# A change to a kernel

A Trainium2 kernel in Tile. Each change is traced through the code before it is run; then its result is given, and at the end why.

## The inputs

From the reference program:

~~~python
D_MODEL = 1024
BATCH = 1
SEQ = 512
DEPTH = 2
HEAD_DIM = 64
D_FF = 2816
ROPE_THETA = 10000.0
NORM_EPS = 1e-6
NEG_INF = -1e30
A_HEADS = 4
A_VDIM = 2 * HEAD_DIM
A_OUT = A_HEADS * A_VDIM
A_QBLOCK = 128
A_SIZES = (2 * A_HEADS * HEAD_DIM, 2 * A_HEADS * HEAD_DIM, A_OUT)
A_COLS = sum(A_SIZES)
B_HEADS = 8
B_DIM = B_HEADS * HEAD_DIM
B_W_RANK = 64
B_A_RANK = 64
B_G_RANK = 128
B_GN_EPS = 64e-5
B_SIZES = (B_DIM, B_DIM, B_DIM, B_W_RANK, B_A_RANK, B_G_RANK)
B_COLS = sum(B_SIZES)
AB_COLS = A_COLS + B_COLS
C_HEADS = 8
C_KV_GROUPS = 2
C_HPG = C_HEADS // C_KV_GROUPS
C_OUT = C_HEADS * HEAD_DIM
C_KVW = C_KV_GROUPS * HEAD_DIM
CMP_BLOCK = 32
CMP_STRIDE = 16
CMP_HIDDEN = 256
SLC_BLOCK = 64
N_SELECT = 16
WINDOW = 512
C_QBLOCK = 64
FORCE_BONUS = 1e4
C_SIZES = (C_OUT, C_KVW, C_KVW, C_KVW, C_KVW, C_KVW, C_KVW, 3 * C_HEADS)
C_COLS = sum(C_SIZES)
D_HEADS = 4
D_QK = 64
D_V = 128
D_OUT = D_HEADS * D_V
D_CHUNK = 64
D_CONV = 4
D_COLS = sum(D_SIZES)
~~~

The reference program's inputs, by name, type and shape:

~~~text
x: float32 [1, 512, 1024]
ffa_norm: float32 [2, 1024]
ffa_gate: float32 [2, 1024, 2816]
ffa_up: float32 [2, 1024, 2816]
ffa_down: float32 [2, 2816, 1024]
mix_norm: float32 [2, 1024]
ffb_norm: float32 [2, 1024]
ffb_gate: float32 [2, 1024, 2816]
ffb_up: float32 [2, 1024, 2816]
ffb_down: float32 [2, 2816, 1024]
ab_w_in: float32 [1, 1024, 3328]
ab_w_out: float32 [1, 1024, 1024]
diff_lam: float32 [1, 4, 64]
diff_subln: float32 [1, 128]
rwkv_mu: float32 [1, 1792]
rwkv_w0: float32 [1, 512]
rwkv_w2: float32 [1, 64, 512]
rwkv_a0: float32 [1, 512]
rwkv_a2: float32 [1, 64, 512]
rwkv_g2: float32 [1, 128, 512]
rwkv_kk: float32 [1, 512]
rwkv_ka: float32 [1, 512]
rwkv_rk: float32 [1, 8, 64]
rwkv_lnw: float32 [1, 512]
rwkv_lnb: float32 [1, 512]
cd_w_in: float32 [1, 1024, 2848]
cd_w_out: float32 [1, 1024, 1024]
nsa_pe_k: float32 [1, 32, 64]
nsa_w1_k: float32 [1, 2048, 256]
nsa_w2_k: float32 [1, 256, 64]
nsa_pe_v: float32 [1, 32, 64]
nsa_w1_v: float32 [1, 2048, 256]
nsa_w2_v: float32 [1, 256, 64]
mlstm_conv_w: float32 [1, 4, 512]
mlstm_conv_b: float32 [1, 512]
mlstm_ig_b: float32 [1, 4]
mlstm_fg_b: float32 [1, 4]
mlstm_norm: float32 [1, 512]
final_norm: float32 [1024]
~~~

## The kernel

This version passes the check below. Parts that the changes do not touch are left out, as marked.

~~~python
import math
from contextlib import ExitStack, contextmanager, nullcontext
import numpy as np
import concourse.bass as bass
import concourse.tile as tile
from concourse import mybir
F32 = mybir.dt.float32
FR = mybir.dt.float32r
BF = mybir.dt.bfloat16
AF = mybir.ActivationFunctionType
ALU = mybir.AluOpType
AX = mybir.AxisListType
P = 128
T = 512
NT = T // P
D = 1024
KD = D // P
DFF = 2816
NF = DFF // P
HF = NF // 2
EPS = 1e-6
NEG = -1e30
LC = 64
NCH = T // LC
EH = math.exp(-0.5)
N_CMP = 31
LEVELS = (2, 4, 8, 16)
def _rope(pos):
    inv = (10000.0 ** (-np.arange(0, 64, 2, dtype=np.float32) / 64)).astype(np.float32)
    ang = np.asarray(pos, np.float32)[:, None] * inv[None, :]
    ang = np.concatenate([ang, ang], axis=-1).astype(np.float32)
    sgn = np.concatenate([-np.ones(32, np.float32), np.ones(32, np.float32)])
    cos, sin = np.cos(ang).T, np.sin(ang).T
    return np.tile(cos, (2, 1)), np.tile(sin, (2, 1)), np.tile(sin * sgn[:, None], (2, 1))
def _pack(parts):
    cols, at = [], {}
    n = 0
    for name, a in parts:
        a = np.asarray(a, np.float32).reshape(P, -1)
        at[name] = (n, a.shape[1])
        n += a.shape[1]
        cols.append(a)
    return np.ascontiguousarray(np.concatenate(cols, axis=1)), at
def _constants():
    p = np.arange(P)
    c128 = np.arange(P)
    s, t = (p % LC)[:, None], np.arange(LC)[None, :]
    main = [
        ("ident", np.eye(P)),
        ("ones", np.ones((P, P))),
        ("causal", np.where(c128[None, :] <= p[:, None], 0.0, NEG)),
        ("causal_t", np.where(p[:, None] <= c128[None, :], 0.0, NEG)),
    ]
    cos, sin, sins = _rope(np.arange(T))
    rope = [("cos", cos), ("sin", sins)]
    rwkv = [
        ("blk", (p[:, None] // LC == c128[None, :] // LC)),
        ("score", np.concatenate([s < t, s <= t], axis=1)),
        ("x1", (t % 2 == 1) & (s == t - 1)),
        ("eye2", s == t),
        ("lev", np.stack([(t // b % 2 == 1) & (s // b == t // b - 1) for b in LEVELS], axis=1)),
        ("reset", np.tile((np.arange(T) % LC != 0), (P, 1))),
    ]
    end = 16 * np.arange(N_CMP) + 31
    ccos, csin, _ = _rope(end)
    tok = np.arange(NT)[None, :, None] * P + p[:, None, None]
    valid = np.zeros((P, NT, 32), bool)
    valid[:, :, :N_CMP] = end[None, None, :] <= tok
    nsa = [
        ("ccos", np.concatenate([ccos, np.zeros((P, 1))], axis=1)),
        ("csin", np.concatenate([csin, np.zeros((P, 1))], axis=1)),
        ("cadd", np.where(valid, 0.0, NEG)),
        ("cmul", valid),
    ]
    return {"main": _pack(main), "rope": _pack(rope), "rwkv": _pack(rwkv), "nsa": _pack(nsa)}
CONST = _constants()
HALF = (slice(0, 64), slice(64, 128))
LAM0 = 0.8 - 0.6 * math.exp(-0.3 * 0)
H64 = lambda ap: ap.rearrange("p (c t) -> p c t", t=LC)
BUFS = {
    "": {"raw": 3, "wsp": 3, "tmp": 3},
    "ffn": {"xi": NT, "xn": 2, "g": 2, "u": 2, "hhi": HF, "hlo": HF},
    "m0": {"rkv": 4, "wag": 2, "tr": 4, "pc": 2, "AR": 2, "Sr0": 2, "Sr1": 2, "X": 3, "Y": 2, "w1": 2, "S": 7, "Sq": 2,
           "bonus": 1, "dq": 1, "dk": 1, "sm_m": 4, "sm_e": 2, "smT": 1, "z": 4, "ss": 2, "junk": 1},
    "m1": {"mqk": 4, "og": 4, "pair": 2, "mz": 3, "pe": 2, "pe_raw": 2, "nqs": 2, "nk": 2, "nkl": 2, "nv": 2, "ce": 2, "cst": 2, "nz": 3, "ethi": 2,
           "etlo": 2, "sm_m": 2, "sm_e": 5, "mvt": 1, "junk": 2},
}
BANKS = {"mm": 2, "s": 2, "t": 2, "ov": 1, "ms": 1}
TURNS = ("mm", "s", "t", "ov", "mm", "s", "t", "ms")
STREAMS0 = {"mm": "mm", "pi": "s", "s": "t", "pc": "ov", "py": "ms", "aux": "ms"}
STREAMS1 = {"aux": "ms", **{n: n for n in BANKS}}
AHEAD = {"inv": 200, "chain": 700}
AHEAD1 = {"k": 20, "comp": 100, "head": 50}
ORDER0 = [("in", 0), ("prep", 0), ("in", 1), ("inv", 0), ("din", 0), ("in", 2), ("chain", 0), ("inv", 1), ("attn", 0),
          ("chain", 1), ("in", 3), ("inv", 2), ("chain", 2), ("din", 1), ("out", 0), ("attn", 1), ("din", 2), ("attn", 2),
          ("din", 3), ("inv", 3), ("attn", 3), ("out", 1), ("out", 2), ("chain", 3), ("out", 3)]
ORDER1 = [("v", 0), ("kvc", 0), ("k", 0), ("q", 0), ("q", 1), ("comp", 0), ("gates", 0), ("v", 1), ("q", 2),
          ("q", 3), ("og", 0), ("k", 1), ("nsa", 3), ("qk", 0), ("qk", 1), ("qk", 2), ("nsa", 2), ("og", 1), ("og", 2),
          ("qk", 3), ("og", 3), ("act", 0), ("val", 0), ("head", 0), ("nsa", 1), ("val", 1), ("head", 1), ("nsa", 0), ("val", 2),
          ("head", 2), ("val", 3), ("head", 3), ("outc", 0), ("outm", 0)]
OUT_LAST = ORDER1[-1][0]
SCALE_DVE = ((1, 1), (3, 1))
class Trunk:
    def __init__(self, ctx, tc, a):
        self.tc, self.nc, self.a = tc, tc.nc, a
        nc = self.nc
        pool = lambda name, bufs, **kw: ctx.enter_context(tc.tile_pool(name=name, bufs=bufs, **kw))
        self.cp = pool("cp", 1)
        self.xp = pool("xp", KD)
        self.xwp = pool("xwp", KD)
        self.raw = pool("raw", BUFS[""]["raw"])
        self.wsp = pool("wsp", BUFS[""]["wsp"])
        self.tmp = pool("tmp", BUFS[""]["tmp"])
        self.ps = pool("ps", 1, space=bass.MemoryType.PSUM)
        self.x, self.vecs = [None] * KD, {}
        self.xw = [None] * KD
        self.rstd = None
        self.table, self.looked_up = None, []
        self.norm_next = True
        arr, at = CONST["main"]
        main = self.cp.tile([P, arr.shape[1]], F32, name="c_main")
        self.main = lambda name: main[:, at[name][0]:at[name][0] + P]
        self.ident, self.ones, self.causal_t = self.main("ident"), self.main("ones"), self.main("causal_t")
        self.load_main = lambda c0, c1: nc.sync.dma_start(main[:, c0:c1], a["c_main"][:, c0:c1])
        self.eps = self.cp.tile([P, 1], F32, name="eps")
        nc.vector.memset(self.eps, EPS)
        self.identb = self.cp.tile([P, P], BF, name="identb")
        self.causal = self.cp.tile([P, 2 * P], BF, name="causal")
    @contextmanager
    def phase(self, name, streams):
        with self.tc.tile_pool(name=name, bufs=1, reuse_waits="tile") as pool:
            self.pool, self.streams, self.turn, self.bufs = pool, streams, 0, BUFS[name]
            yield pool
    def psum(self, stream="mm"):
        if isinstance(self.streams, dict):
            tag = self.streams[stream]
        elif stream == "aux":
            tag = TURNS[-1]
        else:
            tag = self.streams[self.turn % len(self.streams)]
            self.turn += 1
        return self.ps.tile([P, T], F32, name="ps", tag="ps_" + tag, bufs=BANKS[tag])
    def temp(self):
        return self.tmp.tile([P, T], F32, name="t", tag="t")
    def tile(self, name, shape=(P, T), dt=F32):
        return self.pool.tile(list(shape), dt, name=name, bufs=self.bufs.get(name, 1))
    def behind(self, ins, before):
        for b in before:
            self.tc.add_manual_dep(ins.ins, b.ins.name, mybir.DependencyInfo(
                mybir.DependencyClass.NoSync, mybir.DependencyReason.DATA), reason="table")
        return ins
    def act(self, *args, **kw):
        ins = self.nc.scalar.activation(*args, **kw)
        if self.table is not None:
            self.behind(ins, [self.table])
        self.looked_up.append(ins)
    def use_table(self, name):
        load = self.nc.scalar.preload_act_table_set(name)
        self.table = self.behind(load, self.looked_up)
        self.looked_up = []
    def log_exp_table(self):
        self.use_table("natural_log_exp_and_others")
    def load_const(self, pool, name):
        arr, at = CONST[name]
        t = pool.tile([P, arr.shape[1]], F32, name=f"c_{name}")
        self.nc.sync.dma_start(t, self.a[f"c_{name}"])
        return {k: t[:, o:o + n] for k, (o, n) in at.items()}, at
    def load_vectors(self, rows, dma):
        nc = self.nc
        total = sum(n for _, _, n in rows)
        vr = self.tile("vr", (total, P))
# ... lines 172 to 177 left out
        vecs = self.cp.tile([P, total], F32, name="vecs_" + rows[0][0])
# ... lines 179 to 202 left out
    def vec(self, name, i):
        return self.vecs[name][:, i:i + 1]
    def mm3(self, out, w, x, start, stop):
        mm = self.nc.tensor.matmul
        mm(out, w[0], x[0], start=start, stop=False)
        mm(out, w[0], x[1], start=False, stop=False)
        mm(out, w[1], x[0], start=False, stop=stop)
    def weights(self, srcs, shape):
        nc = self.nc
        n = shape[0] * shape[1]
        view = lambda t: t[:, :n].rearrange("p (k c) -> p k c", k=shape[0])
        raw = self.raw.tile([P, D], F32, name="wraw")
# ... lines 215 to 219 left out
        hi = self.wsp.tile([P, D], FR, name="whi")
        lo = self.wsp.tile([P, D], FR, name="wlo")
# ... lines 222 to 224 left out
    def column_weights(self, w, *cols):
        if len(cols) == 1 and isinstance(cols[0], int):
            cols = ((0, cols[0], P),)
        return self.weights([(o, w[:, c:c + n].rearrange("(k p) c -> p k c", p=P)) for o, c, n in cols], (KD, P))
    def split_x(self, src, k, scale=None):
        nc = self.nc
        hi = self.xwp.tile([P, T], FR, name="xhi", tag="xhi")
        lo = self.xwp.tile([P, T], FR, name="xlo", tag="xlo")
        if scale is None:
            nc.scalar.activation(hi, src, AF.Copy)
            nc.vector.tensor_sub(lo, src, hi.bitcast(F32))
        else:
            nc.scalar.activation(hi, src, AF.Copy, scale=scale)
            nc.vector.scalar_tensor_tensor(lo, src, scale, hi.bitcast(F32), op0=ALU.mult, op1=ALU.subtract)
        return hi, lo
    def set_x(self, k, xt, norm=None):
        nc = self.nc
        self.x[k], self.norm_next = xt, norm is not None
        if norm is not None:
            self.xw[k] = self.split_x(xt, k, norm(k))
        self.add_square(k)
        if k == KD - 1 and norm is not None:
            self.set_rstd()
    def add_square(self, k):
        nc = self.nc
        sq = self.temp()
        nc.scalar.activation(sq, self.x[k], AF.Square)
        if k == 0:
            self.acc = sq
        else:
            (nc.gpsimd if self.norm_next else nc.vector).tensor_add(self.acc, self.acc, sq)
    def set_rstd(self):
        nc = self.nc
        p = self.psum("aux")
        with self.tc.high_priority(-20):
            nc.tensor.matmul(p, self.ones, self.acc, start=True, stop=True)
        s = self.temp()
        self.act(s, p, AF.Sqrt, bias=self.eps, scale=1.0 / D)
        self.rstd = self.cp.tile([P, T], F32, name="rstd")
        nc.vector.reciprocal(self.rstd, s)
    def load_x(self, norm, first=()):
        nc, a = self.nc, self.a
        self.load_main(0, P)
        xs = [self.tile("xi", (P, D)) for t in range(NT)]
# ... lines 269 to 276 left out
        def keep(k):
            self.x[k] = self.xp.tile([P, T], F32, name="x")
            nc.scalar.activation(self.x[k], ps[k], AF.Copy)
# ... lines 280 to 287 left out
    def after_load(self):
        nc = self.nc
        self.load_main(P, 4 * P)
        for k in range(KD):
            self.add_square(k)
        self.set_rstd()
        nc.vector.tensor_copy(self.identb, self.ident)
        nc.vector.memset(self.causal[:, :P], 0.0)
        nc.vector.tensor_copy(self.causal[:, P:], self.main("causal"))
        self.late_vectors()
    def ffn(self, wg, wu, wd, norm, load=None, out=None):
        nc = self.nc
        with self.phase("ffn", TURNS if load is None else TURNS[:-1]):
            if load is not None:
                self.load_x(load, (wg, wu))
            for half in range(2):
                hs = []
                for i in range(HF):
# ... lines 306 to 315 left out
                    g = self.tile("g")
                    nc.vector.tensor_mul(g, pg, self.rstd)
                    self.act(g, g, AF.Silu)
                    u = self.tile("u")
                    nc.vector.tensor_mul(u, pu, self.rstd)
                    nc.vector.tensor_mul(u, u, g)
                    hi, lo = self.tile("hhi", dt=FR), self.tile("hlo", dt=FR)
# ... lines 323 to 345 left out
    def project(self, *cols):
        w = self.column_weights(self.w_in, *cols)
        p = self.psum("mm")
        for k in range(KD):
            self.mm3(p, (w[0][:, k], w[1][:, k]), self.xw[k], k == 0, k == KD - 1)
        return p
    def scaled(self, name, *cols, scale=None):
        p = self.project(*cols)
        t = self.tile(name) if name else self.temp()
        if scale is None:
            self.nc.vector.tensor_mul(t, p, self.rstd)
        else:
            self.nc.vector.scalar_tensor_tensor(t, p, scale, self.rstd, op0=ALU.mult, op1=ALU.mult)
        return t
    def out_project(self, w, rows, outs, last, norm, ring=None):
        nc = self.nc
        os_, ws = [], []
        if ring:
            ohi, olo = [self.tile(ring, (P, 2, T), FR).rearrange("p a t -> p (a t)") for _ in range(2)]
        else:
            ohi = self.wsp.tile([P, D], FR, name="whi")
            olo = self.wsp.tile([P, D], FR, name="wlo")
# ... lines 368 to 401 left out
    def rope(self, t, out):
        nc = self.nc
        sw = self.temp()
        for b in range(4):
            nc.sync.dma_start(sw[b * 32:b * 32 + 32, :], t[(b ^ 1) * 32:(b ^ 1) * 32 + 32, :])
        nc.vector.tensor_mul(sw, sw, self.trig["sin"])
        nc.vector.tensor_mul(out, t, self.trig["cos"])
        nc.vector.tensor_add(out, out, sw)
        return out
    def to_tokens(self, t, out, stream, rows=P):
        nc = self.nc
        p = self.psum(stream)
        for i in range(NT):
            nc.tensor.transpose(p[:, i * rows:(i + 1) * rows], t[:rows, i * P:(i + 1) * P], self.ident[:rows, :rows])
        nc.scalar.activation(out, p[:, :NT * rows].rearrange("p (a b) -> p a b", b=rows), AF.Copy)
        return out
    def to_columns(self, toks, stream):
        p = self.psum(stream)
        for i, t in enumerate(toks):
            self.nc.tensor.transpose(p[:, i * P:(i + 1) * P], t, self.ident)
        return p
    def softmax_rows(self, score, G, i, z):
# ... lines 424 to 426 left out
        if i < 2:
            nc.tensor.matmul(s[:, :G * n], self.identb, self.causal[:, None, 2 * P - n:].to_broadcast([P, G, n]),
                             start=True, stop=False)
            for j in range(G):
                score(s[:, j * n:(j + 1) * n], j, False, j == G - 1)
        else:
            score(s[:, :n], 0, True, False)
            nc.tensor.matmul(s[:, i * P:n], self.identb, self.causal[:, P:], start=False, stop=True)
        m = self.tile("sm_m", (P, 4))
        nc.vector.tensor_reduce(m[:, :G], s[:, :G * n].rearrange("p (h t) -> p h t", t=n), AX.X, ALU.max, negate=True)
        e = self.tile("sm_e")
        for j in range(G):
            self.act(e[:, j * n:(j + 1) * n], s[:, j * n:(j + 1) * n], AF.Exp, bias=m[:, j:j + 1], accum_out=z[:, j:j + 1])
        return e
    def transpose_rows(self, e, n, stream):
        nc = self.nc
        p = self.psum(stream)
        for j in range(n):
            nc.tensor.transpose(p[:, j * P:(j + 1) * P], e[:, j * P:(j + 1) * P], self.ident)
        t = self.tile("smT", (P, NT, P))
        nc.vector.tensor_copy(t[:, :n, :].rearrange("p a b -> p (a b)"), p[:, :n * P])
        return t
    def mix0(self, norm):
        a = self.a
        self.w_in, w_out = a["ab_w_in"][0], a["ab_w_out"][0]
        with self.phase("m0", STREAMS0):
# ... lines 453 to 456 left out
            self.dkl = [self.tile("dkl", (P, 2, T), FR)]
            for t in self.dkl:
                for c in range(2):
                    self.nc.gpsimd.memset(t[HALF[1 - c], c, :].bitcast(F32), 0.0)
            low = self.rwkv_low()
            for step, i in ORDER0:
# ... lines 463 to 483 left out
    def shifted(self, c0, row, name):
        nc = self.nc
        p = self.project(c0)
        pr = self.tile("pr", (P, T + 1))
        nc.vector.memset(pr[:, 0:1], 0.0)
        nc.vector.tensor_mul(pr[:, 1:], p, self.rstd)
        t = self.temp()
        nc.scalar.activation(t, pr[:, :T], AF.Copy, scale=self.vec("mu", row))
        out = self.tile(name)
        nc.vector.scalar_tensor_tensor(out, pr[:, 1:], self.mu1[:, row:row + 1], t, op0=ALU.mult, op1=ALU.add)
        return out
    def rwkv_low(self):
        nc = self.nc
        self.mu1 = self.tile("mu1", (P, 14))
        nc.vector.tensor_scalar(self.mu1, self.vecs["mu"], -1.0, 1.0, op0=ALU.mult, op1=ALU.add)
        self.gneps = self.tile("gneps", (P, 2))
        nc.vector.memset(self.gneps[:, 0:1], 64e-5)
        nc.vector.memset(self.gneps[:, 1:2], 1e-12)
        wa = self.shifted(6 * T, 12, "wa")
        gl = self.shifted(6 * T + P, 13, "gl")
        self.act(wa[:64, :], wa[:64, :], AF.Tanh)
        self.act(gl, gl, AF.Sigmoid)
        return wa, gl
    def rwkv_in(self, hp):
        return {"in": [self.shifted((3 + i) * T + hp * P, 4 * i + hp, "rkv") for i in range(3)]}
    def rwkv_prep(self, hp, R, low):
        nc = self.nc
        mm = nc.tensor.matmul
# ... lines 512 to 515 left out
        wag = R["wag"] = self.tile("wag", (P, 2, P))
# ... lines 517 to 519 left out
        p = self.psum("pi")
        mm(p, wag[:64, 0, :], wa[:64, :], start=True, stop=True)
        sig = self.tile("tr")
        self.act(sig, p, AF.Sigmoid, bias=self.vec("w0", hp))
        p = self.psum("pi")
        mm(p, wag[64:, 0, :], wa[64:, :], start=True, stop=True)
        av = self.tile("tr")
        self.act(av, p, AF.Sigmoid, bias=self.vec("a0", hp))
        yield
        self.log_exp_table()
        s = self.tile("tr")
        nc.vector.tensor_tensor_scan(s, K0["reset"], sig, 0.0, ALU.mult, ALU.add)
        end = H64(s)[:, :, LC - 1:LC]
        pc = R["pc"] = self.tile("pc", (P, NCH))
        self.act(pc, end.rearrange("p c o -> p (c o)"), AF.Exp, scale=-EH)
        d = self.tile("tr")
        nc.vector.tensor_sub(H64(d), H64(s), end.to_broadcast([P, NCH, LC]))
        AR = R["AR"] = self.tile("AR", (P, NCH, P))
        BK = R["BK"] = self.tile("BK", (P, NCH, P))
# ... lines 539 to 543 left out
        sq = s
        nc.scalar.activation(sq, k, AF.Square, scale=self.vec("kk", hp))
        p = self.psum("pi")
        mm(p, K0["blk"], sq, start=True, stop=True)
        yield
        self.act(sq, p, AF.Ln, bias=self.gneps[:, 1:2])
# ... lines 550 to 552 left out
        nc.vector.tensor_mul(sq, sq, av)
        for j, h in enumerate(HALF):
            nc.vector.tensor_mul(BK[h, :, 64 * j:64 * j + 64], H64(sq)[h], H64(d)[h])
        nc.vector.tensor_scalar(av, av, 1.0, self.vec("ka", hp), op0=ALU.subtract, op1=ALU.mult)
        nc.vector.scalar_tensor_tensor(k, av, 1.0, k, op0=ALU.add, op1=ALU.mult)
        for j, h in enumerate(HALF):
            nc.vector.tensor_mul(BK[h, :, 64 - 64 * j:128 - 64 * j], H64(k)[h], H64(d)[h])
        yield
        nc.vector.scalar_tensor_tensor(r, r, self.vec("rk", hp), k, op0=ALU.mult, op1=ALU.mult)
        p = self.psum("pi")
        mm(p, K0["blk"], r, start=True, stop=True)
        bonus = R["bonus"] = self.tile("bonus")
        nc.vector.tensor_mul(bonus, p, v)
    def rwkv_inverse(self, R):
        nc = self.nc
        mm = nc.tensor.matmul
        K0 = self.k0
        AR, BK = R["AR"], R["BK"]
# ... lines 571 to 574 left out
        for j in range(2):
            Sa.append(self.tile(f"Sa{j}", square))
            Sr.append(self.tile(f"Sr{j}", square))
        for q in range(2):
            ps = [self.psum("pi") for _ in HALF]
            for c in range(4):
                for p, h in zip(ps, HALF):
                    mm(p[:, c * P:(c + 1) * P], BK[h, 4 * q + c, :], AR[h, 4 * q + c, :], start=True, stop=True)
            for j, p in enumerate(ps):
                for i, t in enumerate((Sa[j], Sr[j])):
# ... lines 585 to 587 left out
        A, X, Y = [self.tile(n, square) for n in "AXY"]
        for j, h in enumerate(HALF):
            nc.vector.transpose(flat(A)[h], flat(Sa[j])[h])
            nc.vector.tensor_mul(X[h], Sa[j][h], bc(K0["x1"])[h])
        nc.vector.tensor_add(X, X, bc(K0["eye2"]))
        nc.vector.transpose(flat(Y), flat(X))
        def products(lhs, rhs):
            p = self.psum("pi")
            for c in range(NCH):
                for h in HALF:
                    mm(p[h, c * LC:(c + 1) * LC], lhs[h, c, :], rhs[h, c, :], start=True, stop=True)
            return H64(p)
        for li in range(len(LEVELS)):
            yield
            p = products(A, X)
            W = self.tile("W", square)
            nc.vector.tensor_mul(W, p, bc(K0["lev"][:, li * LC:(li + 1) * LC]))
            p = products(Y, W)
            X2, Y2 = self.tile("X", square), self.tile("Y", square)
            nc.vector.tensor_add(X2, X, p)
            nc.vector.transpose(flat(Y2), flat(X2))
            X, Y = X2, Y2
# ... lines 610 to 612 left out
        Q = self.tile("W", square)[:, :, :32]
        p = self.psum("pi")
        for c in range(NCH):
            for j in range(2):
                mm(p[hi[j], c * 32:(c + 1) * 32], Sa[j][lo[j], c, 32:], Y[lo[j], c, :32], start=True, stop=True)
        nc.vector.tensor_copy(Q[hi[0]], half(p, hi[0]))
        nc.scalar.activation(Q[hi[1]], half(p, hi[1]), AF.Copy)
        p = self.psum("pi")
        for c in range(NCH):
            for j in range(2):
                mm(p[lo[j], c * 32:(c + 1) * 32], Q[hi[j], c, :], X[hi[j], c, 32:], start=True, stop=True)
        nc.vector.tensor_copy(X[lo[0], :, 32:], half(p, lo[0]))
        nc.scalar.activation(X[lo[1], :, 32:], half(p, lo[1]), AF.Copy)
        R["X"] = X
    def rwkv_chain(self, hp, R, low):
        nc = self.nc
        mm = nc.tensor.matmul
# ... lines 630 to 633 left out
        BT = self.tile("BT", (P, NCH, P))
# ... lines 635 to 639 left out
        UV = self.tile("UV", (P, NCH, P))
        vs = self.tile("BV").rearrange("p (m o t) -> p m o t", o=2, t=LC)
# ... lines 642 to 653 left out
        for c in range(NCH):
            for j, h in enumerate(HALF):
                kr = HALF[1 - j]
                mm(p[h, c * LC:(c + 1) * LC], Sa[j][kr, c, :], UV[kr, c, 64 * j:64 * j + 64], start=True, stop=True)
        BV = self.tile("BV")
        nc.scalar.activation(BV, p, AF.Copy)
        S, Ss = None, []
        for c in range(NCH):
            w1 = BV[:, c * LC:(c + 1) * LC]
            if S is not None:
                pw = self.psum("pc")
                for j, h in enumerate(HALF):
                    mm(pw[h, :64], AR[h, c, :LC], S[h, :], start=True, stop=True)
                w2 = self.tile("w1", (P, LC))
                nc.vector.tensor_add(w2, pw[:, :64], w1)
                w1 = w2
            pu = self.psum("pc")
            for j, h in enumerate(HALF):
                mm(pu[h, :64], X[h, c, :], w1[h, :], start=True, stop=True)
            nc.vector.tensor_copy(UV[:64, c, :64], pu[:64, :64])
            nc.scalar.activation(UV[64:, c, 64:], pu[64:, :64], AF.Copy)
            if c < NCH - 1:
                ps = self.psum("pc")
                for j, h in enumerate(HALF):
                    mm(ps[h, :64], BT[:, c, 64 * j:64 * j + 64], UV[:, c, 64 * j:64 * j + 64], start=True, stop=True)
                S2 = self.tile("S", (P, LC))
                decay = pc[:, c + 1:c + 2]
                if S is None:
                    nc.vector.tensor_scalar(S2, ps[:, :64], decay, None, op0=ALU.mult)
                else:
                    sd = self.tile("Sq", (P, LC))
# ... lines 685 to 687 left out
                S = S2
        py = self.psum("py")
        for c in range(NCH):
            for j, h in enumerate(HALF):
                mm(py[h, c * LC:(c + 1) * LC], UV[:, c, 64 * j:64 * j + 64], Sr[j][:, c, :], start=c == 0, stop=False,
                   skip_group_check=True)
        for c in range(1, NCH):
            for h in HALF:
                mm(py[h, c * LC:(c + 1) * LC], Ss[c - 1][h, :], AR[h, c, LC:], start=False, stop=c == NCH - 1,
                   skip_group_check=True)
        y, q = self.tile("BV"), self.tile("W", (P, NCH, LC)).rearrange("p c x -> p (c x)")
        nc.scalar.activation(y, py, AF.Copy)
        p = self.psum("pc")
        mm(p, K0["blk"], y, start=True, stop=True)
        nc.vector.scalar_tensor_tensor(y, p, -1.0 / 64, y, op0=ALU.mult, op1=ALU.add)
        nc.scalar.activation(q, y, AF.Square)
        p = self.psum("pc")
        mm(p, K0["blk"], q, start=True, stop=True)
        self.act(q, p, AF.Ln, bias=self.gneps[:, 0:1], scale=1.0 / 64)
        self.act(q, q, AF.Exp, scale=-0.5)
        nc.vector.scalar_tensor_tensor(y, y, self.vec("lnw", hp), q, op0=ALU.mult, op1=ALU.mult)
        nc.vector.scalar_tensor_tensor(y, y, self.vec("lnb", hp), R["bonus"], op0=ALU.add, op1=ALU.add)
        p = self.psum("pc")
        mm(p, R["wag"][:, 1, :], gl, start=True, stop=True)
        out = self.tile("ob")
        nc.vector.tensor_mul(out, p, y)
        return out
    def diff_lambda(self):
# ... lines 716 to 719 left out
        ls = self.tile("ls", (P, 2))
# ... lines 721 to 723 left out
        self.nlam = self.tile("nlam", (P, 1))
        nc.vector.tensor_sub(self.nlam, ls[:, 1:2], ls[:, 0:1])
        nc.vector.tensor_scalar(self.nlam, self.nlam, -LAM0, None, op0=ALU.add)
        self.sub8 = self.tile("sub8", (P, 1))
        nc.vector.tensor_scalar(self.sub8, self.vec("subln", 0), 1.0 - LAM0, None, op0=ALU.mult)
    def diff_in(self, h):
# ... lines 730 to 732 left out
        q = self.tile("dq", (P, 2, T), FR)
        for c, rows in enumerate(HALF):
            nc.scalar.activation(q[rows, c, :], t[rows], AF.Copy)
            nc.vector.tensor_sub(q[HALF[1 - c], c, :], t[rows], q[rows, c, :].bitcast(F32))
        t = self.scaled(None, T + h * P)
        t = self.rope(t, t)
        k, kl = self.tile("dk", (P, 2, T), FR), self.dkl[0]
        for c, rows in enumerate(HALF):
            for r in HALF:
                nc.scalar.activation(k[r, c, :], t[rows], AF.Copy)
            nc.vector.tensor_sub(kl[rows, c, :], t[rows], k[rows, c, :].bitcast(F32))
        v = self.to_tokens(self.scaled(None, 2 * T + h * P), self.tile("vtok", (P, NT, P)), "s")
        return q, k, kl, v
    def diff_attend(self, q, k, kl, v):
        nc = self.nc
        mm = nc.tensor.matmul
        on = self.tile("on", (P, NT, P))
        for i in range(NT):
            n = (i + 1) * P
            z = self.tile("z", (P, 2))
            def score(c):
                def emit(out, j, start, stop):
                    mm(out, q[:, c, i * P:n], k[:, c, :n], start=start, stop=False)
                    mm(out, q[:, c, i * P:n], kl[:, c, :n], start=False, stop=stop)
                return emit
            e0, e1 = [self.softmax_rows(score(c), 1, i, z[:, c:c + 1]) for c in range(2)]
# ... lines 759 to 767 left out
            ss = self.tile("ss", (P, 1))
            nc.scalar.activation(on[:, i, :], po[:, :P], AF.Square, accum_out=ss)
            self.act(ss, ss, AF.Ln, bias=self.eps, scale=1.0 / P)
            self.act(ss, ss, AF.Exp, scale=-0.5)
            nc.vector.tensor_scalar(on[:, i, :], po[:, :P], ss, None, op0=ALU.mult)
        p = self.to_columns([on[:, i, :] for i in range(NT)], "s")
        out = self.tile("oa")
        nc.vector.tensor_scalar(out, p, self.sub8, None, op0=ALU.mult)
        return out
    def mix1(self, norm):
        a = self.a
        self.w_in, w_out = a["cd_w_in"][0], a["cd_w_out"][0]
        with self.phase("m1", STREAMS1):
            self.k1, _ = self.load_const(self.pool, "nsa")
            self.trig, _ = self.load_const(self.pool, "rope")
            N, M = {"q": self.tile("nq", (P, 4, T))}, {}
            N["out"], N["blk"] = self.tile("oc", (P, 4, T)), self.tile("blk", (P, 4, P))
            self.nc.gpsimd.memset(N["blk"], 0.0)
            for step, i in ORDER1:
                with self.tc.high_priority(AHEAD1[step]) if AHEAD1.get(step) else nullcontext():
                    self.mix1_step(step, i, N, M, w_out, norm)
    def mix1_step(self, step, i, N, M, w_out, norm):
# ... lines 790 to 803 left out
        elif step == "nsa":
            self.nsa_rows(N, i)
        elif step == "qk":
            M["qk", i] = self.mlstm_in(i)
        elif step == "og":
            M["og", i] = self.scaled("og", 2336 + i * P)
        elif step == "act":
            self.use_table("silu_and_others")
            for t in (M["qk", j] for j in range(4)):
                self.act(t, t, AF.Silu)
            self.use_table("sigmoid_and_others")
            for t in (M["og", j] for j in range(4)):
                self.act(t, t, AF.Sigmoid)
            self.log_exp_table()
        elif step == "val":
            M["vt", i] = self.mlstm_values(i)
        elif step == "head":
            M["om", i] = self.mlstm_head(i, M["gates"], [M["qk", j] for j in range(4)], M["vt", i], M["og", i])
        elif step == "outm":
            parts = [self.halves(self.tile("pair", (P, 2, T), FR)) for _ in range(2)], [[self.tile("mqk", dt=FR)] for _ in range(4)]
            self.out_project4(w_out, T, P, [M["om", k] for k in range(4)], parts, OUT_LAST == step, norm)
        else:
            parts = [[self.halves(self.tile(n, shape, FR)) for _ in range(2)]
                     for n, shape in (("nv", (P, NT, 2, 2, 64)), ("nk", (P, 2, T)))]
            self.out_project4(w_out, 0, 64, [N["out"][:, k] for k in range(4)], parts, OUT_LAST == step, norm)
    def halves(self, t):
        names = " ".join("abcd"[:len(t.shape) - 1])
        t = t.rearrange(f"p {names} -> p ({names})")
        return [t[:, :T], t[:, T:]]
    def mix1_gates(self):
        nc, a = self.nc, self.a
        g = self.scaled(None, (0, 1280, 24), (32, 2328, 4), (64, 2332, 4))
        bias = self.tile("gbias", (P, 1))
        nc.sync.dma_start(bias[32:36, :], a["mlstm_ig_b"].rearrange("o h -> h o"))
        nc.sync.dma_start(bias[64:68, :], a["mlstm_fg_b"].rearrange("o h -> h o"))
        self.act(g[:24, :], g[:24, :], AF.Sigmoid)
        gt = self.to_tokens(g, self.tile("gt", (P, NT, 24)), "s", rows=24)
        li, lf = self.temp()[:4, :], self.temp()[:4, :]
        y, b = self.tile("pm", (P, T + 3))[:4, :T], self.tile("dm")[:4, :]
        m = self.tile("fm", (4, T))
        nc.vector.tensor_scalar(li, g[32:36, :], bias[32:36, :], None, op0=ALU.add)
        nc.vector.tensor_scalar(y, g[64:68, :], bias[64:68, :], None, op0=ALU.add)
        nc.scalar.activation(lf, y, AF.Abs)
        self.log_exp_table()
        self.act(lf, lf, AF.Exp, scale=-1.0)
        self.act(lf, lf, AF.Ln, bias=1.0)
        nc.vector.scalar_tensor_tensor(lf, y, 0.0, lf, op0=ALU.min, op1=ALU.subtract)
        nc.vector.memset(y, 1.0)
        nc.vector.tensor_tensor_scan(b, y, lf, 0.0, ALU.mult, ALU.add)
        nc.vector.tensor_sub(li, li, b)
        nc.vector.tensor_tensor_scan(m, li, li, 0.0, ALU.max, ALU.max)
        nc.vector.tensor_add(b, b, m)
        ccol = self.to_tokens(li, self.tile("ccol", (P, NT, 4)), "s", rows=4)
        mcol = self.to_tokens(b, self.tile("mcol", (P, NT, 4)), "s", rows=4)
        self.act(mcol, mcol, AF.Exp, scale=-1.0)
        return gt, m, ccol, mcol
    def mlstm_in(self, i):
        nc = self.nc
        p = self.project(1304 + i * P)
        pr = self.tile("pm", (P, T + 3))
        nc.vector.memset(pr[:, :3], 0.0)
        nc.vector.tensor_mul(pr[:, 3:], p, self.rstd)
        t = self.tile("mqk")
        nc.scalar.activation(t, pr[:, :T], AF.Identity, scale=self.vec("cw", i), bias=self.vec("cb", i))
        for j in range(1, 4):
            nc.vector.scalar_tensor_tensor(t, pr[:, j:j + T], self.vec("cw", 4 * j + i), t, op0=ALU.mult, op1=ALU.add)
        return t
    def mlstm_values(self, h):
        v = self.scaled(None, 1816 + h * P)
        vt = self.tile("mvt", (P, NT, P + 1))
        self.nc.vector.memset(vt[:, :, P:], 1.0)
        self.to_tokens(v, vt[:, :, :P], "ms")
        return vt
    def mlstm_head(self, h, gates, qk, vt, og):
        nc = self.nc
        mm = nc.tensor.matmul
        _, m, ccol, mcol = gates
        rows = HALF[h % 2]
        q, k = qk[h // 2][rows], qk[2 + h // 2][rows]
        p = self.psum("ms")
        mm(p, self.ident[:4, h:h + 1].to_broadcast([4, P]), m, start=True, stop=True)
        pm = self.tile("pm", (P, T + 3))[:, :T]
        nc.scalar.activation(pm, p, AF.Copy)
        dm = self.tile("dm")
        nc.vector.tensor_sub(dm.rearrange("p (a b) -> p a b", b=P), pm.rearrange("p (a b) -> p a b", b=P),
                             self.causal_t[:, None, :].to_broadcast([P, NT, P]))
        ws = []
        for r in range(NT):
            s0 = r * P
            if r % 2 == 0:
                pair = self.tile("pair", (P, 2, T))
            w = pair[:, r % 2]
            c = ccol[:, r, h:h + 1]
            self.act(w[:, s0:s0 + P], dm[:, s0:s0 + P], AF.Exp, bias=c, scale=-1.0)
            if r < NT - 1:
                self.act(w[:, s0 + P:], pm[:, s0 + P:], AF.Exp, bias=c, scale=-1.0)
            p = self.psum("ms")
            mm(p[:, s0:], k[:, s0:s0 + P], q[:, s0:], start=True, stop=True)
            nc.vector.scalar_tensor_tensor(w[:, s0:], p[:, s0:], 0.125, w[:, s0:], op0=ALU.mult, op1=ALU.mult)
            ws.append(w)
        hn = self.tile("hn", (P, NT, P))
        z = self.tile("mz", (P, 2, NT))
        for s in range(NT):
            p = self.psum("ms")
            for r in range(s + 1):
                mm(p[:, :P + 1], ws[r][:, s * P:(s + 1) * P], vt[:, r, :], start=r == 0, stop=r == s)
            zs = z[:, 0, s:s + 1]
            nc.scalar.activation(zs, p[:, P:P + 1], AF.Abs)
            nc.vector.tensor_max(zs, zs, mcol[:, s, h:h + 1])
            nc.vector.reciprocal(zs, zs)
            nc.vector.tensor_scalar(hn[:, s, :], p[:, :P], zs, None, op0=ALU.mult)
            junk = self.tile("junk", (P, P))
            nc.scalar.activation(junk, hn[:, s, :], AF.Square, accum_out=z[:, 1, s:s + 1])
        self.act(z[:, 1, :], z[:, 1, :], AF.Ln, bias=self.eps, scale=1.0 / P)
        self.act(z[:, 1, :], z[:, 1, :], AF.Exp, scale=-0.5)
        nc.vector.tensor_mul(hn, hn, z[:, 1, :][:, :, None].to_broadcast([P, NT, P]))
        p = self.to_columns([hn[:, s, :] for s in range(NT)], "ms")
        nc.vector.scalar_tensor_tensor(og, p, self.vec("mn", h), og, op0=ALU.mult, op1=ALU.mult)
        return og
    def compress(self, zts, buf):
        nc, a = self.nc, self.a
        zs = buf.rearrange("p (w m g n) -> p w m g n", w=2, m=16, g=2)
        w1 = []
        for w_, (zt, side) in enumerate(zip(zts, "kv")):
            z2 = self.tile("pair", (P, 2, T))
            nc.scalar.activation(z2[:64, 0, :], zt[:64, :], AF.Copy)
            nc.sync.dma_start(z2[64:, 0, :T - 1], zt[:64, 1:])
            nc.sync.dma_start(z2[:64, 1, :], zt[64:, :])
            nc.scalar.activation(z2[64:, 1, :T - 1], zt[64:, 1:], AF.Copy)
            pe = self.tile("pe", (P, 16))
            pr = self.tile("pe_raw", (16, P))
            nc.sync.dma_start(pr, a[f"nsa_pe_{side}"][0].rearrange("(m o) d -> m (o d)", o=2))
            p = self.psum("ms")
            nc.tensor.transpose(p[:, :16], pr, self.ident[:16, :16])
            nc.vector.tensor_copy(pe, p[:, :16])
            for m in range(16):
                nc.vector.tensor_scalar(zs[:, w_, m, :, :N_CMP], z2[:, :, 2 * m:2 * m + 16 * (N_CMP - 1) + 1:16],
                                        pe[:, m:m + 1], None, op0=ALU.add)
            w1.append(a[f"nsa_w1_{side}"][0].rearrange("(m p) c -> p m c", p=P))
        ph = self.psum("ov")
        for m0 in range(0, 16, 4):
            ws = []
            for w_ in range(2):
                ws.append(self.tile("nkl", (P, 2, T)).rearrange("p g t -> p (g t)").rearrange("p (m c) -> p m c", m=4))
                nc.sync.dma_start(ws[w_], w1[w_][:, m0:m0 + 4, :])
            for m in range(4):
                for w_, rows in enumerate(HALF):
                    nc.tensor.matmul(ph[rows, :2 * P], zs[:, w_, m0 + m].rearrange("p g n -> p (g n)"), ws[w_][:, m, :],
                                     start=m0 + m == 0, stop=m0 + m == 15)
        both = self.tile("hn", (P, NT, P)).rearrange("p a b -> p (a b)")
        hx, hr = both[:, :2 * P], both[:, 2 * P:]
        nc.scalar.activation(hx, ph[:, :2 * P], AF.Copy)
        nc.scalar.activation(hr, ph[:, :2 * P], AF.Square)
        nc.vector.tensor_scalar(hr, hr, 0.044715, 1.0, op0=ALU.mult, op1=ALU.add)
        nc.vector.tensor_mul(hr, hr, hx)
        nc.vector.tensor_scalar(hr, hr, -40.0, None, op0=ALU.max)
        self.act(hr, hr, AF.Exp, scale=-2.0 * math.sqrt(2.0 / math.pi))
        nc.vector.tensor_scalar(hr, hr, 1.0, None, op0=ALU.add)
        nc.vector.reciprocal(hr, hr)
        nc.vector.tensor_mul(hr, hr, hx)
        p = self.psum("ms")
        for i in range(2):
            nc.tensor.transpose(p[:, i * P:(i + 1) * P], hr[:, i * P:(i + 1) * P], self.ident)
        hid = self.tile("hid", (P, 2, 2, 64))
        nc.vector.tensor_copy(hid.rearrange("p i w c -> p (i w c)"), p[:, :2 * P])
        return hid
    def nsa_compress(self, N):
        nc, a = self.nc, self.a
        mm = nc.tensor.matmul
        w2 = self.tile("w2", (P, 2, 3, 64))
        nc.sync.dma_start(w2[:, :, 0, :], a["nsa_w2_k"][0].rearrange("(i p) d -> p i d", p=P))
        nc.sync.dma_start(w2[:, :, 2, :], a["nsa_w2_v"][0].rearrange("(i p) d -> p i d", p=P))
        nc.vector.tensor_scalar(w2[:, :, 1, :32], w2[:, :, 0, 32:], -1.0, None, op0=ALU.mult)
        nc.vector.tensor_copy(w2[:, :, 1, 32:], w2[:, :, 0, :32])
        hid = N["c"][:, :, 0]
        p = self.psum("ms")
        for w_ in range(2):
            for g in range(2):
                for i in range(2):
                    mm(p[64 * g:64 * g + 64, w_ * 32:w_ * 32 + N_CMP], w2[:, i, w_, :], hid[:, i, g * 32:g * 32 + N_CMP],
                       start=i == 0, stop=i == 1)
        kcmp = self.tile("kcmp", (P, 2, N_CMP))
        nc.vector.tensor_mul(kcmp[:, 0, :], p[:, :N_CMP], self.k1["ccos"][:, :N_CMP])
        nc.vector.tensor_mul(kcmp[:, 1, :], p[:, 32:32 + N_CMP], self.k1["csin"][:, :N_CMP])
        nc.vector.tensor_add(kcmp[:, 0, :], kcmp[:, 0, :], kcmp[:, 1, :])
        hid = N["c"][:, :, 1]
        p = self.psum("ms")
        for h in range(4):
            for g in range(2):
                for i in range(2):
                    mm(p[32 * h:32 * h + N_CMP, g * 64:g * 64 + 64], hid[:, i, g * 32:g * 32 + N_CMP], w2[:, i, 2, :],
                       start=i == 0, stop=i == 1, tile_position=(0, 32 * h))
        vcmp = self.tile("vcmp", (P, 2, 2, 64), FR)
        nc.vector.memset(vcmp.bitcast(F32), 0.0)
        for h in range(4):
            r = slice(32 * h, 32 * h + N_CMP)
            self.stack_parts(vcmp[r], p[r, :P].rearrange("p (g e) -> p g e", g=2))
        N["kcmp"], N["vcmp"] = kcmp, vcmp
    def stack_parts(self, out, p):
        self.nc.scalar.activation(out[..., 0, :], p, AF.Copy)
        self.nc.vector.tensor_sub(out[..., 1, :], p, out[..., 0, :].bitcast(F32))
    def split_rows(self, p, name, shape):
        hi, lo = [self.tile(name + n, shape, FR) for n in ("hi", "lo")]
        self.nc.scalar.activation(hi, p, AF.Copy)
        self.nc.vector.tensor_sub(lo, p, hi.bitcast(F32))
        return hi, lo
    def nsa_values(self, t):
        p = self.psum("t")
        for i in range(NT):
            self.nc.tensor.transpose(p[:, i * P:(i + 1) * P], t[:, i * P:(i + 1) * P], self.ident)
        v = self.tile("nv", (P, NT, 2, 2, 64), FR)
        self.stack_parts(v, p.rearrange("p (a g d) -> p a g d", a=NT, g=2))
        return v
    def nsa_keys(self, t):
        nc = self.nc
        t = self.rope(t, t)
        hi = self.temp().bitcast(FR)
        nc.scalar.activation(hi, t, AF.Copy)
        k, lo = self.tile("nk", (P, 2, T), FR), self.tile("nkl", (P, 2, T), FR)
        for g, rows in enumerate(HALF):
            nc.gpsimd.memset(lo[HALF[1 - g], g, :].bitcast(F32), 0.0)
            nc.vector.tensor_sub(lo[rows, g, :], t[rows], hi[rows].bitcast(F32))
        for g in range(2):
            for rows in HALF:
                nc.gpsimd.dma_start(k[rows, g, :], hi[HALF[g]])
        return k, lo
    def nsa_queries(self, N, i, g):
        nc = self.nc
        q = N["q"][HALF[g], :, i * P:(i + 1) * P]
        out = self.tile("nqs", (P, 4, P), FR)
        nc.scalar.activation(out[HALF[g]], q, AF.Copy)
        nc.vector.tensor_sub(out[HALF[1 - g]], q, out[HALF[g]].bitcast(F32))
        return out
    def nsa_rows(self, N, i):
        nc = self.nc
        mm = nc.tensor.matmul
        flat = lambda v: v.rearrange("p s d -> p (s d)")
        cmp = self.nsa_compressed(N, i)
        for g in range(2):
            po = self.psum("ov")
            for part in cmp[g]:
                mm(po, flat(N["vcmp"][:, g]), part, start=part is cmp[g][0], stop=False)
            q = self.nsa_queries(N, i, g)
            for b in range(2):
                self.nsa_selected(N, b, i, g, q, po)
            out = N["out"][HALF[g], :, i * P:(i + 1) * P]
            po = po.rearrange("p (h q) -> p h q", q=P)
            nc.scalar.activation(out, po[64:], AF.Copy)
            nc.vector.tensor_add(out, out, po[:64])
    def nsa_selected(self, N, b, i, g, q, po):
        nc = self.nc
        mm = nc.tensor.matmul
# ... lines 1056 to 1058 left out
        G = max(1, NT // (i + 1))
        es = []
        for h in range(0, 4, G):
            hh = 4 * g + h
            z = self.tile("nz", (P, 4))[:, :G]
            def score(out, j, start, stop):
                mm(out, q[:, h + j, :], k[:, g, :n], start=start, stop=False)
                mm(out, q[:, h + j, :], kl[:, g, :n], start=False, stop=stop)
            e = self.softmax_rows(score, G, i, z)
            nc.vector.reciprocal(z, z)
# ... lines 1069 to 1076 left out
        for j in range(i + 1):
# ... lines 1078 to 1081 left out
            for part in parts:
                mm(po, vv[:, j, g].rearrange("p s d -> p (s d)"), part, start=False, stop=b == 1 and j == i and part is parts[1])
    def nsa_compressed(self, N, i):
        nc = self.nc
        mm = nc.tensor.matmul
# ... lines 1087 to 1089 left out
        e = self.tile("ce", (P, 8, N_CMP))
        bc = lambda t, n=8: t[:, i * 32:i * 32 + N_CMP][:, None, :].to_broadcast([P, n, N_CMP])
        for g in range(2):
            p = self.psum("s")
            p3 = p[:, :P].rearrange("p (h n) -> p h n", n=32)
            for h in range(4):
                mm(p3[:, h, :N_CMP], q[HALF[g], h, cols], kcmp[HALF[g], 0, :], start=True, stop=True)
            nc.vector.tensor_add(e[:, 4 * g:4 * g + 4], p3[:, :, :N_CMP], bc(self.k1["cadd"], 4))
        st = self.tile("cst", (P, 2, 8))
# ... lines 1099 to 1116 left out
    def finish_part(self, k):
        nc = self.nc
        if k == 0:
            self.xo = self.tile("xo", (P, NT, D))
        xn = self.tile("xn")
        nc.scalar.activation(xn, self.x[k], AF.Copy, scale=self.vec("fin", k))
        p = self.psum()
        for t in range(NT):
            nc.tensor.transpose(p[:, t * P:(t + 1) * P], xn[:, t * P:(t + 1) * P], self.ident)
        nc.vector.tensor_copy(self.xo[:, :, k * P:(k + 1) * P], p.rearrange("p (t f) -> p t f", t=NT))
    def finish(self, out):
        nc = self.nc
        p = self.psum("aux")
        for t in range(NT):
            nc.tensor.matmul(p[:, t:t + 1], self.acc[:, t * P:(t + 1) * P], self.ones[:, :1], start=True, stop=True)
        r = self.tile("fr", (P, NT))
        self.act(r, p[:, :NT], AF.Sqrt, bias=self.eps, scale=1.0 / D)
# ... lines 1134 to 1141 left out
def tile_trunk(tc, a, out):
    with ExitStack() as ctx:
        tr = Trunk(ctx, tc, a)
        norm = lambda name, layer: (lambda k: tr.vec(name, KD * layer + k))
        for layer in range(2):
            tr.ffn(a["ffa_gate"][layer], a["ffa_up"][layer], a["ffa_down"][layer], norm("mix", layer),
                   norm("ffa", 0) if layer == 0 else None)
            (tr.mix0, tr.mix1)[layer](norm("ffb", layer))
            tr.ffn(a["ffb_gate"][layer], a["ffb_up"][layer], a["ffb_down"][layer], norm("ffa", 1) if layer == 0 else None,
                   out=out if layer == 1 else None)
_INS = ['x', 'ffa_norm', 'ffa_gate', 'ffa_up', 'ffa_down', 'mix_norm', 'ffb_norm', 'ffb_gate', 'ffb_up', 'ffb_down',
# ... lines 1153 to 1156 left out
_OUTS = [((1, 512, 1024), 'float32')]
def kernel(**inputs):
# ... lines 1159 to 1161 left out
    from concourse.bass_utils import run_bass_kernel_spmd as _run
    nc = _bacc.Bacc("TRN2", target_bir_lowering=False, num_devices=1)
    arrays, aps = {}, {}
    given = {name: np.ascontiguousarray(inputs[name]) for name in _INS}
    given.update({f"c_{name}": arr for name, (arr, _) in CONST.items()})
    for name, a in given.items():
        arrays[f"in_{name}_dram"] = a
        aps[name] = nc.dram_tensor(f"in_{name}_dram", a.shape, _mybir.dt.from_np(a.dtype), kind="ExternalInput").ap()
    (shape, dtype), = _OUTS
    out = nc.dram_tensor("out_0_dram", shape, _mybir.dt.from_np(np.dtype(dtype)), kind="ExternalOutput").ap()
# ... lines 1172 to 1176 left out
~~~

## The check

Each version is built for the chip and then run in the instruction-level simulator with its race detector on. The run must end, and the outputs must be finite and agree with the reference within bounds. A version can fail by a data race, a semaphore race, a deadlock, NaN or inf, wrong values, a read of memory that it has not written, or a refusal by the build. The simulator fills memory that was never written with NaN and refuses most reads of bytes that still belong to an earlier tile. Tile gives a tile its slot at its first write; tiles of one tag take their slots in the order in which the code first writes them, while other ready work may be reordered; a deadlock over slots is found when the kernel is built.

## Change 1, to the kernel above

~~~diff
--- before.py
+++ after.py
@@ -83,7 +83,7 @@
     "m0": {"rkv": 4, "wag": 2, "tr": 4, "pc": 2, "AR": 2, "Sr0": 2, "Sr1": 2, "X": 3, "Y": 2, "w1": 2, "S": 7, "Sq": 2,
            "bonus": 1, "dq": 1, "dk": 1, "sm_m": 4, "sm_e": 2, "smT": 1, "z": 4, "ss": 2, "junk": 1},
     "m1": {"mqk": 4, "og": 4, "pair": 2, "mz": 3, "pe": 2, "pe_raw": 2, "nqs": 2, "nk": 2, "nkl": 2, "nv": 2, "ce": 2, "cst": 2, "nz": 3, "ethi": 2,
-           "etlo": 2, "sm_m": 2, "sm_e": 5, "mvt": 1, "junk": 2},
+           "etlo": 2, "sm_m": 2, "sm_e": 5, "mvt": 1},
 }
 BANKS = {"mm": 2, "s": 2, "t": 2, "ov": 1, "ms": 1}
 TURNS = ("mm", "s", "t", "ov", "mm", "s", "t", "ms")
@@ -878,8 +878,15 @@
         nc = self.nc
         mm = nc.tensor.matmul
         _, m, ccol, mcol = gates
-        rows = HALF[h % 2]
+        rows, other = HALF[h % 2], HALF[1 - h % 2]
         q, k = qk[h // 2][rows], qk[2 + h // 2][rows]
+        ks = self.tile("nqs", (P, 4, P), FR).rearrange("p h q -> p (h q)")
+        qh, ql = self.tile("mqh", dt=FR), self.tile("mql", dt=FR)
+        nc.scalar.activation(ks[rows], k, AF.Copy)
+        nc.vector.tensor_sub(ks[other], k, ks[rows].bitcast(F32))
+        for r in HALF:
+            nc.scalar.activation(qh[r], q, AF.Copy)
+            nc.vector.tensor_sub(ql[r], q, qh[rows].bitcast(F32))
         p = self.psum("ms")
         mm(p, self.ident[:4, h:h + 1].to_broadcast([4, P]), m, start=True, stop=True)
         pm = self.tile("pm", (P, T + 3))[:, :T]
@@ -898,7 +905,8 @@
             if r < NT - 1:
                 self.act(w[:, s0 + P:], pm[:, s0 + P:], AF.Exp, bias=c, scale=-1.0)
             p = self.psum("ms")
-            mm(p[:, s0:], k[:, s0:s0 + P], q[:, s0:], start=True, stop=True)
+            mm(p[:, s0:], ks[:, s0:s0 + P], qh[:, s0:], start=True, stop=False)
+            mm(p[:, s0:], ks[:, s0:s0 + P], ql[:, s0:], start=False, stop=True)
             nc.vector.scalar_tensor_tensor(w[:, s0:], p[:, s0:], 0.125, w[:, s0:], op0=ALU.mult, op1=ALU.mult)
             ws.append(w)
         hn = self.tile("hn", (P, NT, P))
@@ -912,8 +920,7 @@
             nc.vector.tensor_max(zs, zs, mcol[:, s, h:h + 1])
             nc.vector.reciprocal(zs, zs)
             nc.vector.tensor_scalar(hn[:, s, :], p[:, :P], zs, None, op0=ALU.mult)
-            junk = self.tile("junk", (P, P))
-            nc.scalar.activation(junk, hn[:, s, :], AF.Square, accum_out=z[:, 1, s:s + 1])
+            nc.scalar.activation(p[:, :P], hn[:, s, :], AF.Square, accum_out=z[:, 1, s:s + 1])
         self.act(z[:, 1, :], z[:, 1, :], AF.Ln, bias=self.eps, scale=1.0 / P)
         self.act(z[:, 1, :], z[:, 1, :], AF.Exp, scale=-0.5)
         nc.vector.tensor_mul(hn, hn, z[:, 1, :][:, :, None].to_broadcast([P, NT, P]))
@@ -964,13 +971,13 @@
         p = self.psum("ms")
         for i in range(2):
             nc.tensor.transpose(p[:, i * P:(i + 1) * P], hr[:, i * P:(i + 1) * P], self.ident)
-        hid = self.tile("hid", (P, 2, 2, 64))
+        hid = self.tile("mvt", (P, NT, P + 1)).rearrange("p a b -> p (a b)")[:, :256].rearrange("p (i w c) -> p i w c", i=2, w=2)
         nc.vector.tensor_copy(hid.rearrange("p i w c -> p (i w c)"), p[:, :2 * P])
         return hid
     def nsa_compress(self, N):
         nc, a = self.nc, self.a
         mm = nc.tensor.matmul
-        w2 = self.tile("w2", (P, 2, 3, 64))
+        w2 = self.tile("dm").rearrange("p (i w d) -> p i w d", i=2, w=4)
         nc.sync.dma_start(w2[:, :, 0, :], a["nsa_w2_k"][0].rearrange("(i p) d -> p i d", p=P))
         nc.sync.dma_start(w2[:, :, 2, :], a["nsa_w2_v"][0].rearrange("(i p) d -> p i d", p=P))
         nc.vector.tensor_scalar(w2[:, :, 1, :32], w2[:, :, 0, 32:], -1.0, None, op0=ALU.mult)
~~~

### Trace

1. Hunks in order.
- (a) `BUFS["m1"]` loses `"junk": 2`; the tag is no longer allocated in `mlstm_head`.
- (b) `mlstm_head` gains `ks` (tag `nqs`, 2 slots, [128, 512] FR) and new tags `mqh`, `mql` (1 slot each, [128, 512] FR), written by ScalarE copies and VectorE subtractions across partition halves.
- (c) The score matmul becomes a group of two FR matmuls with K = 128 into `p[:, s0:]`, bank `ps_ms`.
- (d) The `Square` writes its main output to PSUM `p[:, :P]` instead of SBUF `junk`.
- (e) `hid` moves to tag `mvt` (1 slot, [128, 4, 129] fp32), first 256 columns.
- (f) `w2` moves to tag `dm` (1 slot, [128, 512] fp32), viewed (2, 4, 64).

2. Hunks (b), (c), values. For h = 0, `rows` = 0:64 and `other` = 64:128. `ks[0:64]` = hi(k) and `ks[64:128]` = k − hi(k). `qh` holds hi(q) in both halves and `ql` holds q − hi(q) in both. The first matmul contracts 128 partitions: khi·qhi + klo·qhi; the second adds khi·qlo + klo·qlo. The total is k·q. For h = 1 and h = 3 the halves swap and the sum is the same. Every partition and column of `ks`, `qh`, `ql` is written under its own name before the matmuls. For r = 0, 2, 3 the output is columns 0:512, 256:512, 384:512, within one bank, with `start=True` on the first matmul only.

3. Does `ql` read `qh[rows]` before it is written? The line is `nc.vector.tensor_sub(ql[r], q, qh[rows].bitcast(F32))`, inside `for r in HALF`, right after `nc.scalar.activation(qh[r], q, AF.Copy)`. For h = 0: trip r = 0:64 writes `qh[0:64]` and reads `qh[0:64]`; trip r = 64:128 reads `qh[0:64]` again, already written. For h = 1, `rows` = 64:128: trip r = 0:64 writes `qh[0:64]` only, then the subtraction reads `qh[64:128]`, which this tile first writes on the second trip. Step 2 overlooked this source operand: for odd heads `ql[0:64]` is formed from unwritten bytes. Tag `mqh` has one slot, so those bytes still belong to the `qh` of head 0. Tile tracks dependencies in program order, so the later write of `qh[64:128]` is ordered after this read. The simulator refuses most reads of bytes that belong to an earlier tile, and such a read happens at ("head", 1) on every schedule.

4. Operand legality in (b). `tensor_sub(ks[other], k, ks[rows])` and `tensor_sub(ql[r], q, qh[rows])` have both SBUF inputs starting at `rows.start`, 0 or 64. The Trainium skill, VectorE: DVE Perf Modes, states that the back end refuses tensor_tensor when its SBUF inputs start on different partitions; here they match. Outputs start at 0 or 64 with 64 partitions, the form `diff_in` prints in `nc.scalar.activation(k[r, c, :], t[rows], AF.Copy)`. Both matmul operands are FR and are produced by writes of FR dtype. Neighbours on ScalarE are Copy, which the skill's ScalarE page lists among the functions of every table set, so no table order is disturbed.

5. Tag `nqs`, can it deadlock? In ORDER1 the heads interleave with `nsa`: head 0, nsa 1, head 1, nsa 0, head 2, head 3. `ks` is last read by the r = 3 matmul of its head; each `q` of `nsa_queries` is last read by score matmuls in `nsa_selected` of the same g. Each tile is finished in program order before the second later tile is written, so two slots suffice. The shape [128, 4, 128] is unchanged.

6. Hunk (f), tag `dm`, one slot. Order of writes: `w2` at ("comp", 0), `b = self.tile("dm")[:4, :]` at ("gates", 0), then `dm` in each head. `w2` is last read by the `vcmp` matmuls in `nsa_compress`, which depend on nothing from gates. The branch lines for `comp` and `kvc` are left out of `mix1_step`; by ORDER1 both precede gates. `b` is last read in `to_tokens(b, ...)`. The chain has no cycle. The view is 2 × 4 × 64 = 512; w = 0, 1, 2 are written and only those are read (`w_` in 0..1, and `w2[:, i, 2, :]`). The DMA steps i by 256 elements inside a partition, ending at column 447.

7. Hunk (e), tag `mvt`, one slot. `hid` is fully written, 256 columns, by `tensor_copy` and is read as `N["c"][:, :, 0]` and `[:, :, 1]` in `nsa_compress`. The first `vt` is written at ("val", 0), later in the program: `memset(vt[:, :, P:], 1.0)` on VectorE, which must hold until the `hid` readers end. Those are TensorE matmuls fed by earlier VectorE work, and Tile grants the slot only from the free pool. `vt` writes columns :128 through `to_tokens` and column 128 by the memset, so no byte of `hid` is read under the new name.

8. Hunk (d). `p[:, :P]` is read by `tensor_scalar(hn[:, s, :], p[:, :P], zs, ...)` on VectorE; the `Square` reads `hn[:, s, :]`, so it follows that read by a true dependency. The earlier `Abs` on `p[:, P:P + 1]` feeds `zs`, which precedes `hn`. The Trainium skill, PSUM — Partial Sum Buffer, allows ScalarE writes of 4-byte dtypes and warns about two engines on one bank; the output is fp32, and the next `psum("ms")` tile, one slot, is granted after all accessors of this `p`, the `Square` included. Its first matmul has `start=r == 0`, so the squares are overwritten. Trips s = 0, 2, 3 behave alike.

9. Space, per partition. Added: `mqh` and `mql`, 2048 + 2048 = 4096 bytes. Removed: `junk` 2 × 512 = 1024, `hid` 256 × 4 = 1024, `w2` 384 × 4 = 1536, total 3584. Net growth is 512 bytes; `mvt` (2064) and `dm` (2048) keep their sizes. The full total cannot be formed because allocations in `mix1_step`, `nsa_selected` and `out_project4` are left out, and a refusal for space is not shown by the printed lines. Removing `junk` removes only its slot waits.

10. Weighing. The tag sharing in steps 5 to 7 builds without a cycle and the PSUM write of step 8 is ordered through `hn`. A refusal for 512 extra bytes is possible but unsupported. The fault of step 3 is certain: head 0 runs clean, and head 1 reads `qh[64:128]` while those bytes still belong to head 0's tile. The forecast is a refused read of another tile's data at `tensor_sub(ql[r], q, qh[rows].bitcast(F32))`, ahead of any wrong value it would cause.

Verdict before the run: it reads memory that it has not written, or goes out of bounds (chance of passing: 3 in 100).

### Result

The version read memory that it had not written, or went out of bounds.

~~~text
RuntimeError: Attempt to read data for sbuf tensor mqh_13616 (id: 1932) accessed memory that's potentially conflicting with
  - mqh_13217 (line 146, 
~~~

## Trying a fix

Step 3 found it: `mqh_13616` (id 1932) is the tile being read, and `mqh_13217` is the earlier tile; line 146 belongs to the latter, where the message is cut. Both halves of `qh` must be written before either subtraction; splitting the loop serves every head.

~~~diff
--- before.py
+++ after.py
@@ -887,4 +887,5 @@
         for r in HALF:
             nc.scalar.activation(qh[r], q, AF.Copy)
+        for r in HALF:
             nc.vector.tensor_sub(ql[r], q, qh[rows].bitcast(F32))
         p = self.psum("ms")
~~~

Two copies now fill all 128 partitions of `qh` before any subtraction, so `qh[rows]` is written for even and odd heads alike. No tile, slot or byte is added, and the earlier build was not refused. The risk left is a fault beyond head 1 that the stop hid, such as in the PSUM `Square`; its read of `hn` orders it, and the operand sums stay the same, so a pass is likely. Chance of passing: 90 in 100.

The patched version passed the check.

The run confirms that writing `qh[rows]` before its readers cures the fault in the simulator; the patched version was not run on a chip. "Both halves of `qh` must be written before either subtraction" is false: each subtraction reads only `qh[rows]`. No part of the change is given up. No run tested the shared tags or the `Square` into PSUM alone. The printed lines show no other place to mend.

## Why change 1 failed

The deciding rule stands under "The check": the simulator refuses most reads of bytes that still belong to an earlier tile, so a half has to be written under its own tile before a subtraction such as this one reads it. Before the change the score matmul read `k` and `q` directly, so no such half existed.

A chip would be harmed too (not run). By the code, `ql[0:64]` of head 1 becomes q of head 1 minus hi(q) of head 0 instead of a small remainder, and the second score matmul multiplies it by `ks[0:64]`. For odd heads that half is the low part of k, so the error is scaled by that remainder; its size against the bounds is not known.

The trace in hindsight. Step 3 decided it, by running the loop for an odd head. Step 2 was false for the odd heads: its sentence "For h = 1 and h = 3 the halves swap and the sum is the same" does not hold in the failing version; step 3 corrected this inside the trace. Step 8 was inexact for s = 3: the next `ms` tile there is the one of `to_columns`, which transposes write, not a matmul with `start=r == 0`. The byte counts of step 9 hold, and its open doubt on space is settled, since the version was built and ran. The patched version keeps the shared tags `nqs`, `dm`, `mvt` and the `Square` into `p[:, :P]`, and its pass agrees with the conclusions of steps 5 to 8 in the simulator, though no run tested them singly. Steps 5, 6, 7 and 9 rested partly on left-out lines, such as those of `nsa_selected`, `mix1_step` and `out_project4`.

To carry over. When a loop fills both partition halves of a tile and reads back a half chosen by a parity such as `h % 2`, run it for both parities and check that this half is written before its first read.
